# A change to a kernel

A Trainium2 kernel in Tile. Each change is traced through the code before it is run; then its result is given, and at the end why.

## The inputs

From the reference program:

~~~python
D_MODEL = 2048
BATCH = 1
SEQ = 512
DEPTH = 1
D_MIX = D_MODEL
D_LRU = D_MIX // 2
D_RWKV = D_MIX - D_LRU
LRU_HEADS = 4
LRU_HEAD_DIM = D_LRU // LRU_HEADS
CONV_WIDTH = 4
LRU_C = 8.0
RWKV_HEAD_DIM = 64
RWKV_HEADS = D_RWKV // RWKV_HEAD_DIM
W_LORA = 64
A_LORA = 64
G_LORA = 160
RWKV_PROJ_W = 3 * D_RWKV + W_LORA + A_LORA + G_LORA
IN_W = 2 * D_LRU + RWKV_PROJ_W
D_FF = -(-8 * D_MODEL // (3 * 256)) * 256
N_MOD = 6
RMS_EPS = 1e-6
GN_EPS = 64e-5
L2_EPS = 1e-12
kernel_name = "hybrid_rglru_rwkv7_adaln_layer"
_IN_SPLITS = [D_LRU, 2 * D_LRU]
_RWKV_SPLITS = [int(s) for s in np.cumsum([D_RWKV, D_RWKV, D_RWKV, W_LORA, A_LORA])]
_first_inputs = setup_inputs
~~~

The reference program's inputs, by name, type and shape:

~~~text
x: float32 [1, 512, 2048]
c: float32 [1, 2048]
w_ada: float32 [1, 2048, 12288]
b_ada: float32 [1, 12288]
norm_mix_g: float32 [1, 2048]
w_in: float32 [1, 2048, 5408]
conv_w: float32 [1, 4, 1024]
conv_b: float32 [1, 1024]
lru_wa: float32 [1, 4, 256, 256]
lru_ba: float32 [1, 1024]
lru_wx: float32 [1, 4, 256, 256]
lru_bx: float32 [1, 1024]
lru_lambda: float32 [1, 1024]
rwkv_mu: float32 [1, 3360]
rwkv_w0: float32 [1, 1024]
rwkv_w2: float32 [1, 64, 1024]
rwkv_a0: float32 [1, 1024]
rwkv_a2: float32 [1, 64, 1024]
rwkv_g2: float32 [1, 160, 1024]
rwkv_k_k: float32 [1, 1024]
rwkv_k_a: float32 [1, 1024]
rwkv_r_k: float32 [1, 16, 64]
rwkv_ln_g: float32 [1, 1024]
rwkv_ln_b: float32 [1, 1024]
w_out: float32 [1, 2048, 2048]
norm_ffn_g: float32 [1, 2048]
w_gu: float32 [1, 2048, 11264]
w_down: float32 [1, 5632, 2048]
final_norm_g: float32 [2048]
~~~

## The kernel

This version passes the check below. Parts that the changes do not touch are left out, as marked.

~~~python
from contextlib import ExitStack
import numpy as np
import concourse.bass as bass
import concourse.tile as tile
from concourse import mybir
F32 = mybir.dt.float32
BF16 = mybir.dt.bfloat16
F32R = mybir.dt.float32r
AF = mybir.ActivationFunctionType
ALU = mybir.AluOpType
AX = mybir.AxisListType
PSUM = bass.MemoryType.PSUM
DRAM = bass.MemoryType.DRAM
P = 128
S = 512
D = 2048
KT = D // P
D_LRU = 1024
D_FF = 5632
FT = D_FF // P
NPAIR = 8
NCH = 8
C = 64
# ... lines 24 to 55 left out
def _constants():
# ... lines 57 to 66 left out
    con[:, _COFF["xinit"]:][:, :P] = (
        np.arange(32)[None, :, None] == 8 * np.arange(4)[None, None, :] + r).reshape(P, P)
# ... lines 69 to 72 left out
class Layer:
    def __init__(self, ctx, tc, ins, out):
        self.ctx, self.tc, self.nc, self.i, self.out = ctx, tc, tc.nc, ins, out
    def vec(self, name, j=0):
        o = _VOFF[name] + j
        return self.vecs[:, o:o + 1]
# ... lines 79 to 81 left out
    def ps(self, tag):
        return self.psum.tile([P, S], F32, tag=tag, name=f"ps_{tag}", bufs=self.psb[tag])
    def split_into(self, hi, lo, src):
        nc = self.nc
        nc.scalar.copy(out=hi, in_=src)
        nc.vector.tensor_tensor(out=lo, in0=src, in1=hi.bitcast(F32), op=ALU.subtract)
    def open_weights(self, ctx, name, cols, raw, split):
        self.wp = ctx.enter_context(self.tc.tile_pool(name=name, bufs=2))
        self.wc, self.wb = cols, (raw, split)
    def load_split(self, src, n):
        raw = self.wp.tile([P, self.wc], F32, tag="raw", name="wraw", bufs=self.wb[0])
        self.nc.sync.dma_start(out=raw[:, :n], in_=src)
        hi = self.wp.tile([P, self.wc], F32R, tag="whi", name="whi", bufs=self.wb[1])
        lo = self.wp.tile([P, self.wc], F32R, tag="wlo", name="wlo", bufs=self.wb[1])
        with self.tc.high_priority():
            self.split_into(hi[:, :n], lo[:, :n], raw[:, :n])
        return hi, lo
    def mm3(self, ps, w, x, start, stop):
        mm = self.nc.tensor.matmul
        mm(ps, lhsT=w[0], rhs=x[0], start=start, stop=False)
        mm(ps, lhsT=w[0], rhs=x[1], start=False, stop=False)
        self.pe = mm(ps, lhsT=w[1], rhs=x[0], start=False, stop=stop).ins
    def gemm_steps(self, ps, src, acts):
        nk = len(acts)
        kp = self.wc // P
        for k0 in range(0, nk, kp):
            kn = min(kp, nk - k0)
            hi, lo = self.load_split(src[:, k0 * P:(k0 + kn) * P], kn * P)
            for k in range(kn):
                sl = slice(k * P, (k + 1) * P)
                self.mm3(ps, (hi[:, sl], lo[:, sl]), acts[k0 + k], k0 + k == 0, k0 + k == nk - 1)
                yield
    def gemm(self, *args):
        for _ in self.gemm_steps(*args):
            pass
    def weave(self, streams, filler):
        t = 0.0
        live = [[g, 0.0, None] for g in streams]
        fcond = None
        while live:
            for st in live:
                if st[1] <= t and (st[2] is None or st[2]()):
                    try:
                        with self.tc.issue_after(self.pe):
                            dur, lat, st[2] = next(st[0])
                        t += dur
                        st[1] = t + lat
                    except StopIteration:
                        live.remove(st)
                    break
            else:
                if filler is not None and (fcond is None or fcond()):
                    try:
                        fcond = next(filler)
                        t += 0.65
                    except StopIteration:
                        filler = None
                else:
                    t = min(st[1] for st in live if st[2] is None or st[2]())
    def mod_pair(self, j):
# ... lines 142 to 149 left out
        nc.vector.tensor_tensor(out=self.mod[:, j:j + 17:16], in0=part, in1=self.vecs[:, o:o + 17:16],
                                op=ALU.add)
    def mod_steps(self, js, pool, tags):
        nc = self.nc
        n = len(js)
        part = self.small.tile([P, n, 4], F32, tag="adaparts", name="adaparts", bufs=1)
        for h in range(4):
            sl = slice(h * S, (h + 1) * S)
            cb = pool.tile([P, S], F32, tag=tags[0], name="cbq", bufs=tags[1])
            nc.sync.dma_start(out=cb, in_=self.csilu[:, sl].to_broadcast([P, S]))
            for m, j in enumerate(js):
                t = pool.tile([P, S], F32, tag=tags[2], name="adaq", bufs=tags[3])
                nc.sync.dma_start(out=t, in_=self.i["w_ada"][j, :, sl])
                nc.vector.scalar_tensor_tensor(out=t, in0=t, scalar=1.0, in1=cb, op0=ALU.mult,
                                               op1=ALU.mult, accum_out=part[:, m, h:h + 1])
                yield
        dst = self.mod[:, js[0]:js[0] + n]
        nc.vector.tensor_reduce(out=dst, in_=part, op=ALU.add, axis=AX.X)
        o = _VOFF["b_ada"] + js[0]
        nc.vector.tensor_tensor(out=dst, in0=dst, in1=self.vecs[:, o:o + n], op=ALU.add)
    def mod_cols(self, *args):
        for _ in self.mod_steps(*args):
            pass
    def mod_scale(self, col, sc, g):
        self.nc.vector.scalar_tensor_tensor(
            out=col, in0=self.mod[:, sc:sc + 1], scalar=1.0, in1=g, op0=ALU.add, op1=ALU.mult)
    def square(self, acc, x, k, pool):
        if k == 0:
            self.nc.scalar.activation(out=acc, in_=x, func=AF.Square)
        else:
            t = pool.tile([P, S], F32, tag="ft", name="sqt", bufs=2)
            self.nc.scalar.activation(out=t, in_=x, func=AF.Square)
            self.nc.vector.tensor_tensor(out=acc, in0=acc, in1=t, op=ALU.add)
    def norm(self, acc, tag):
        nc = self.nc
        ps = self.ps(tag)
        for j in range(4):
            nc.tensor.matmul(ps[:, j:j + 1], lhsT=acc[:, j * P:(j + 1) * P], rhs=self.ones[:, 0:1],
                             start=True, stop=True)
        t = self.small.tile([P, 4], F32, tag="rstd", name="rstd", bufs=1)
        nc.scalar.activation(out=t, in_=ps[:, 0:4], func=AF.Sqrt, scale=1.0 / D, bias=self.eps[:, 0:1])
        nc.vector.reciprocal(out=t, in_=t)
        ps = self.ps(tag)
        for j in range(4):
            sl = slice(j * P, (j + 1) * P)
            nc.vector.tensor_scalar(out=acc[:, sl], in0=self.con("ident"), scalar1=t[:, j:j + 1],
# ... lines 196 to 220 stand in the diff
        self.y = [None] * 16
        self.ydram = [self.dram.tile([P, S], F32, name=f"y{j}") for j in range(16)]
        self.cons = self.const.tile([P, NCON], F32, name="cons")
        self.vecs = self.const.tile([P, NVEC], F32, name="vecs")
        self.mod = self.const.tile([P, 96], F32, name="mod")
        self.cols = self.const.tile([P, 32], F32, name="cols")
        self.eps = self.const.tile([P, 2], F32, name="eps")
        self.ones = self.const.tile([P, P], F32, name="ones")
        nc.gpsimd.memset(self.ones, 1.0)
        nc.gpsimd.memset(self.eps[:, 0:1], RMS_EPS)
        nc.gpsimd.memset(self.eps[:, 1:2], GN_EPS)
        self.after_project = None
        self.mixing()
        self.channel()
    def open_ada(self, ctx):
        self.ada = ctx.enter_context(self.tc.tile_pool(name="ada", bufs=2))
        self.cbc = self.ada.tile([P, D], F32, name="cbc", tag="cbc", bufs=1)
    def load_c(self):
# ... lines 239 to 241 left out
        for j in range(4):
            sl = slice(j * S, (j + 1) * S)
            ps = self.ps("mm")
            nc.tensor.matmul(ps, lhsT=self.ones[0:1, :], rhs=row[:, sl], start=True, stop=True)
            nc.scalar.activation(out=self.cbc[:, sl], in_=ps, func=AF.Silu)
    def mixing(self):
        nc, tc, i = self.nc, self.tc, self.i
        rctx = self.ctx.enter_context(ExitStack())
        self.mix_setup(rctx)
        with ExitStack() as ctx:
            self.open_ada(ctx)
            with tc.tile_pool(name="xs", bufs=1) as xs:
                self.rpool = xs
                xt = [xs.tile([P, S], F32, name=f"x{k}") for k in range(KT)]
                acc = xs.tile([P, S], F32, name="sqacc")
                for k in range(KT):
                    nc.sync.dma_start(out=xt[k], in_=i["x"][:, k])
                    self.square(acc, xt[k], k, xs)
# ... lines 260 to 264 left out
                nc.vector.tensor_scalar(out=self.omm, in0=self.vecs[:, o:o + 27], scalar1=-1.0, scalar2=1.0,
                                        op0=ALU.mult, op1=ALU.add)
                rstd = acc
                nc.scalar.copy(out=rstd, in_=self.norm(acc, "mm"))
                self.h = []
                ps7 = [self.ps(t) for t in ("mm", "mm", "gr", "gr", "st", "ch", "ch")]
                more = [i["w_in2"][0]] + [i["w_in1"][m] for m in range(3)]
                part = [xs.tile([P, S], F32, name=f"part{e}") for e in range(4)]
                def quarter(e, q, tag="y"):
# ... lines 274 to 276 left out
                    hi, lo = self.load_split(more[e][:, q * S:(q + 1) * S], S)
                    for k in range(4):
                        sl = slice(k * P, (k + 1) * P)
                        self.mm3(ps, (hi[:, sl], lo[:, sl]), self.h[4 * q + k], q + k == 0, k == 3)
                    if q < 3:
                        nc.scalar.copy(out=part[e], in_=ps)
                    return ps
                for k in range(KT):
                    self.mod_pair(k)
                    if k == 5:
# ... lines 287 to 293 stand in the diff
                        for m in range(n):
                            sl = slice(m * P, (m + 1) * P)
                            self.mm3(ps7[4 * z + m], (hi[:, sl], lo[:, sl]), self.h[k], k == 0, k == KT - 1)
                    if k % 4 == 3 and k < KT - 1:
                        for e in range(4):
                            quarter(e, k // 4)
                for m in range(3):
                    self.lora_act(m, ps7[m], xs)
                kvr = [self.mix(ps7[3 + m], m, 0) for m in range(3)]
                u1 = quarter(0, 3)
                kvr1 = [self.mix(quarter(1 + m, 3, "mm"), m, 1) for m in range(3)]
# ... lines 305 to 308 left out
    def rwkv_weave(self, kvr0, kvr1, u0):
# ... lines 310 to 312 left out
        self.done = {"main": 0, "built": 0, "inv": 0, "chunks": 0, "out": 0, "gate": 0}
        done = self.done
        def kvr(pr):
            new = []
            for m in range(3):
                ps = self.ps("mm")
                yield from self.gemm_steps(ps, i["w_in1"][3 * pr - 3 + m], self.h)
                if done["built"] < 2 * (pr - 1):
                    yield lambda: done["built"] >= 2 * (pr - 1)
                new.append(self.mix(ps, m, pr))
            self.kvr.append(new)
        def filler():
            for _ in self.lru_conv(0, u0):
                pass
            yield from self.lru_gelu(0, self.rw, ("t4", "t5", 1))
            yield from self.lru_gates(0)
            self.lru_out(0)
            for pr in range(2, NPAIR):
                j = pr // 2
                if pr % 2 == 0:
                    yield from self.lru_conv(j)
                    yield from kvr(pr)
                    yield from self.lru_gates(j)
                else:
                    yield from kvr(pr)
# ... lines 338 to 344 stand in the diff
            yield from self.project(self.ya, 1, "mm")
        def mods():
            for j in range(32, 64 + 4, 16):
                for _ in self.mod_steps(range(j, min(j + 16, 64 + 4)), self.rw, ("cbq", 1, "adaq", 2)):
                    yield 0, MODLAT[j // 16 - 2], None
                done["gate"] = 1
        def mains():
            for pr in range(NPAIR):
                yield 0, 0, lambda: done["built"] >= 2 * pr and len(self.kvr) > pr and done["out"] >= pr - 1
                yield from self.rwkv_main(pr)
        def halves(hf):
            for pr in range(NPAIR):
                yield 0, 0, lambda: (done["main"] > pr and done["built"] == 2 * pr + hf
                                     and done["chunks"] >= NCH * (pr - 1) + 4 * hf + 4)
                yield from self.rwkv_half(pr, hf)
        def chains():
            for pr in range(NPAIR):
                yield 0, 0, lambda: done["inv"] > 2 * pr
                yield from self.rwkv_chain(pr)
        self.filler = filler()
        self.weave([chains(), halves(0), halves(1), mains(), mods()], self.filler)
    def load_y(self, k, pool, fp=None):
        t = self.y[k]
        if t is None:
            if fp is None:
                t = self.wp.tile([P, self.wc], F32, tag="raw", name="yraw", bufs=self.wb[0])[:, :S]
# ... lines 371 to 378 stand in the diff
        for m in range(KT):
            p = self.ps(tags[m % len(tags)])
            yield from self.gemm_steps(p, self.i["w_out"][half, m], ys)
            self.nc.vector.scalar_tensor_tensor(
                out=self.x1[m], in0=p, scalar=self.mod[:, 32 + m:33 + m], in1=self.x1[m],
                op0=ALU.mult, op1=ALU.add)
            if self.after_project is not None:
                self.after_project(m)
    def mix_setup(self, ctx):
        nc = self.nc
        self.mx = ctx.enter_context(self.tc.tile_pool(name="mix", bufs=1))
# ... lines 390 to 394 left out
    def shift_mix(self, ps, mu, j, tag, pool=None):
        nc = self.nc
        t = (pool or self.mx).tile([P, S], F32, tag=tag, name=f"mix_{tag}", bufs=2)
        muc = self.vec(mu, j)
        o = _VOFF[mu] + j - _VOFF["mu_lora"]
        nc.scalar.activation(out=t, in_=ps, func=AF.Identity, scale=self.omm[:, o:o + 1])
        nc.vector.scalar_tensor_tensor(out=t[:, 1:], in0=ps[:, :S - 1], scalar=muc, in1=t[:, 1:],
                                       op0=ALU.mult, op1=ALU.add)
        return t
    def rwkv_setup(self, ctx):
        nc, tc = self.nc, self.tc
        self.rw = ctx.enter_context(tc.tile_pool(name="rw", bufs=1))
# ... lines 407 to 412 left out
        for nm in ("b", "k", "a", "bt", "v", "xt"):
# ... lines 414 to 417 left out
    def lora_act(self, m, ps, pool):
        nc = self.nc
        t = self.shift_mix(ps, "mu_lora", m, "ft", pool)
# ... lines 421 to 423 left out
        mv = pool.tile([P, S], F32, tag="lo", name="lora_mv", bufs=1)
        if m == 0:
            wr, ar = slice(0, 64), slice(64, 128)
            nc.scalar.activation(out=t[wr], in_=t[wr], func=AF.Tanh)
            moves = [(self.lw, wr, ar, 1), (self.la, ar, wr, 1)]
        else:
            nc.scalar.activation(out=t, in_=t, func=AF.Sigmoid)
            nc.scalar.copy(out=self.ls[0:32], in_=t[0:32])
            g = slice(96, 128)
            moves = [(self.ls, g, slice(32, 64), 0), (self.ls, g, slice(64, 96), 1)]
        for d, src, dst, low in moves:
            if d is not self.ls or not low:
                nc.scalar.copy(out=d[src], in_=t[src])
            if low:
                nc.vector.tensor_tensor(out=t[src], in0=t[src], in1=d[src].bitcast(F32), op=ALU.subtract)
            nc.sync.dma_start(out=mv[dst], in_=t[src])
            nc.scalar.copy(out=d[dst], in_=mv[dst])
    def full(self, tag, bufs=1):
        return self.rw.tile([P, S], F32, tag=tag, name=f"rw_{tag}", bufs=bufs)
    def rwkv_main(self, pr):
        nc, rw, full = self.nc, self.rw, self.full
        mm = nc.tensor.matmul
        tt, stt = nc.vector.tensor_tensor, nc.vector.scalar_tensor_tensor
        k, v, r = self.kvr[pr]
        raw = full("t3")[:, :256]
        nc.sync.dma_start(out=raw, in_=self.i["lora_w"][pr][:, :256])
        whi, wlo = (rw.tile([P, 256], F32R, tag="lw" + n, name="rw_lw" + n) for n in "hl")
        self.split_into(whi, wlo, raw)
        yield 0, 3.5, None
        def lora(ps, j, x):
            rows, cols = slice(64 * j, 64 * j + 64), slice(j * P, j * P + P)
            mm(ps, lhsT=whi[:, cols], rhs=x, start=True, stop=False)
            mm(ps, lhsT=wlo[rows, cols], rhs=x[rows], start=False, stop=True)
        ps = self.ps("st")
        lora(ps, 0, self.lw)
        sg = full("t1")
        nc.scalar.activation(out=sg, in_=ps, func=AF.Sigmoid, bias=self.vec("rwkv_w0", pr))
        ps = self.ps("gr")
        lora(ps, 1, self.la)
        a = full("a")
        nc.scalar.activation(out=a, in_=ps, func=AF.Sigmoid, bias=self.vec("rwkv_a0", pr))
        yield 0.86, LM1, None
        cum = full("t2")
        nc.vector.tensor_tensor_scan(out=cum, data0=self.keep, data1=sg, initial=0.0,
                                     op0=ALU.mult, op1=ALU.add)
# ... lines 469 to 477 left out
        nc.scalar.activation(out=kk, in_=k, func=AF.Identity, scale=self.vec("rwkv_k_k", pr))
        sq = full("t1")
        nc.scalar.activation(out=sq, in_=kk, func=AF.Square)
        ps = self.ps("st")
        mm(ps, lhsT=self.con("bones"), rhs=sq, start=True, stop=True)
        ss = full("t2")
# ... lines 484 to 487 left out
        stt(out=q, in0=q, scalar=-0.5, in1=ss, op0=ALU.mult, op1=ALU.mult)
        stt(out=kk, in0=q, scalar=1.5, in1=kk, op0=ALU.add, op1=ALU.mult)
        tt(out=kk, in0=kk, in1=rn, op=ALU.mult)
        ka1 = full("t1")
        nc.vector.tensor_scalar(out=ka1, in0=a, scalar1=-1.0, scalar2=self.vec("rwkv_k_a", pr),
                                op0=ALU.add, op1=ALU.mult)
        stt(out=k, in0=ka1, scalar=1.0, in1=k, op0=ALU.add, op1=ALU.mult)
        rk = full("t2")
        stt(out=rk, in0=r, scalar=self.vec("rwkv_r_k", pr), in1=k, op0=ALU.mult, op1=ALU.mult)
        yield 0.85, LM2, None
        ps = self.ps("st")
        mm(ps, lhsT=self.con("bones"), rhs=rk, start=True, stop=True)
        bv = full("bv", 2)
        tt(out=bv, in0=v, in1=ps, op=ALU.mult)
        tt(out=a, in0=a, in1=kk, op=ALU.mult)
        self.pairs.append((k, v, r, kk, a, pb, pi, pcs, bv, []))
        self.done["main"] += 1
        yield 0.85, LM3, None
    def rwkv_half(self, pr, hf):
        nc, rw = self.nc, self.rw
        mm = nc.tensor.matmul
        tt, stt = nc.vector.tensor_tensor, nc.vector.scalar_tensor_tensor
# ... lines 510 to 515 left out
        stt(out=ar[:, :, :C], in0=pb[:, 4 * hf:4 * hf + 4, :C], scalar=-1.0, in1=half(kk, hf),
            op0=ALU.mult, op1=ALU.mult)
        tt(out=ar[:, :, C:], in0=pb[:, 4 * hf:4 * hf + 4, 1:], in1=half(r, hf), op=ALU.mult)
        for g in range(2):
            rows, cols = slice(g * C, g * C + C), slice(g * C, g * C + C)
# ... lines 521 to 525 left out
        pv = self.ps("st").rearrange("p (c x) -> p c x", x=P)
# ... lines 527 to 531 left out
        for g in range(2):
            rows, cols = slice(g * C, g * C + C), slice(g * C, g * C + C)
            nc.scalar.copy(out=bvv[rows, :, cols], in_=pv[rows, :, :C])
        ps = self.ps("gr")
# ... lines 536 to 539 left out
        tt(out=gb, in0=pv, in1=gm.unsqueeze(1).to_broadcast([P, 4, P]), op=ALU.mult)
# ... lines 541 to 543 left out
        stt(out=d, in0=gb[:, :, 32:64], scalar=self.m01[:, 1:2], in1=d, op0=ALU.mult, op1=ALU.add)
        ps = self.ps("gr")
# ... lines 546 to 548 left out
        for g in range(2):
            rows, cols = slice(g * C, g * C + C), slice(g * C, g * C + C)
# ... lines 551 to 553 left out
        tt(out=rkt, in0=pv[:, :, C:], in1=gm[:, C:].unsqueeze(1).to_broadcast([P, 4, C]), op=ALU.mult)
# ... lines 555 to 557 left out
            ps = self.ps("st")
# ... lines 559 to 569 left out
    def rwkv_chain(self, pr):
        nc, rw, full = self.nc, self.rw, self.full
        mm = nc.tensor.matmul
        tt, stt = nc.vector.tensor_tensor, nc.vector.scalar_tensor_tensor
        pcs, bv, parts = self.pairs[pr][-3:]
        lw = self.i["lora_w"][pr]
        def small(tag, bufs=2):
# ... lines 577 to 580 left out
        raw = small("w", 1)
        nc.sync.dma_start(out=raw, in_=lw[:, 256:384])
        nc.scalar.copy(out=ws, in_=raw)
        tt(out=ws[32:64], in0=raw[32:64], in1=ws[32:64].bitcast(F32), op=ALU.subtract)
        yps = self.ps("y")
        sbd = None
        for c in range(NCH):
# ... lines 588 to 591 left out
            ba, bt, bvv, xt = (self.bd[n][hf][:, cc] for n in ("a", "bt", "v", "xt"))
            ps = self.ps("ch")[:, :P]
# ... lines 594 to 599 left out
            ps = self.ps("ch")[:, :P]
# ... lines 601 to 606 left out
                ps = self.ps("ch")[:, :P]
# ... lines 608 to 628 left out
        ps = self.ps("ch")
        mm(ps, lhsT=self.con("bones"), rhs=q, start=True, stop=True)
# ... lines 631 to 634 left out
        stt(out=q, in0=ps, scalar=self.eps[:, 1:2], in1=q, op0=ALU.add, op1=ALU.mult)
        nc.vector.tensor_scalar(out=q, in0=q, scalar1=-0.5, scalar2=1.5, op0=ALU.mult, op1=ALU.add)
        stt(out=y, in0=yps, scalar=self.vec("rwkv_ln_g", pr), in1=rn, op0=ALU.mult, op1=ALU.mult)
        tt(out=y, in0=y, in1=q, op=ALU.mult)
        stt(out=y, in0=y, scalar=self.vec("rwkv_ln_b", pr), in1=bv, op0=ALU.add, op1=ALU.add)
        ps = self.ps("ch")
        mm(ps, lhsT=wg, rhs=self.lg, start=True, stop=False)
        mm(ps, lhsT=ws, rhs=self.ls, start=False, stop=True)
        tt(out=y, in0=y, in1=ps, op=ALU.mult)
# ... lines 644 to 646 left out
    def inverse(self, hf, dg, gb):
        nc, rw = self.nc, self.rw
        mm = nc.tensor.matmul
        tt = nc.vector.tensor_tensor
        at = rw.tile([P, 32, 32], F32, tag=f"at{hf}", name="rw_at")
# ... lines 652 to 656 left out
        for s in range(31):
# ... lines 658 to 660 left out
            tt(out=x[:, s + 1:, :j], in0=x[:, s + 1:, :j], in1=pr[:, :n, :j], op=ALU.add)
        xn = rw.tile([P, 32, 4], F32, tag=f"at{hf}", name="rw_xn")
# ... lines 663 to 666 left out
        xt = self.bd["xt"][hf]
        for g in range(4):
            rows = slice(g * 32, g * 32 + 32)
            nc.gpsimd.tensor_scalar(out=xt[rows, :, rows], in0=xs[rows], scalar1=1.0,
                                    scalar2=None, op0=ALU.mult)
        yield 0, INVLAT, None
        ps = self.ps("gr").rearrange("p (c x) -> p c x", x=P)
        for c in range(4):
            for g in range(2):
                q0, q1 = slice(g * C, g * C + 32), slice(g * C + 32, g * C + C)
                mm(ps[q1, c, :32], lhsT=gb[q0, c, 32:C], rhs=xn[q0, :, c], start=True, stop=True)
        rt = rw.tile([P, 4, 32], F32, tag=f"x{hf}", name="rw_rt")
        for g in range(2):
            q1 = slice(g * C + 32, g * C + C)
            nc.scalar.copy(out=rt[q1], in_=ps[q1, :, :32])
        yield 0.43, HOP, None
        ps = self.ps("gr").rearrange("p (c x) -> p c x", x=P)
        for c in range(4):
            for g in range(2):
                q0, q1 = slice(g * C, g * C + 32), slice(g * C + 32, g * C + C)
                mm(ps[q0, c, :32], lhsT=rt[q1, c, :], rhs=xs[q1, c, :], start=True, stop=True)
        for g in range(2):
            q0, q1 = slice(g * C, g * C + 32), slice(g * C + 32, g * C + C)
            nc.scalar.copy(out=xt[q0, :, q1], in_=ps[q0, :, :32])
        yield 0.43, 1.4, None
        self.done["inv"] += 1
    def lru_setup(self, ctx):
        nc = self.nc
        self.lp = ctx.enter_context(self.tc.tile_pool(name="lru", bufs=2))
# ... lines 696 to 699 left out
        ts, tt = nc.vector.tensor_scalar, nc.vector.tensor_tensor
        ts(out=n, in0=lam, scalar1=-1.0, scalar2=None, op0=ALU.mult)
        tt(out=e, in0=lam, in1=n, op=ALU.min)
        nc.scalar.activation(out=e, in_=e, func=AF.Exp)
        ts(out=d, in0=e, scalar1=2.0, scalar2=None, op0=ALU.add)
        nc.vector.reciprocal(out=d, in_=d)
        tt(out=z, in0=e, in1=d, op=ALU.mult)
        tt(out=q, in0=z, in1=z, op=ALU.mult)
        nterm = 9
        ts(out=s, in0=q, scalar1=2.0 / (2 * nterm - 1), scalar2=2.0 / (2 * nterm - 3),
           op0=ALU.mult, op1=ALU.add)
        for j in range(nterm - 3, -1, -1):
            tt(out=s, in0=s, in1=q, op=ALU.mult)
            ts(out=s, in0=s, scalar1=2.0 / (2 * j + 1), scalar2=None, op0=ALU.add)
        tt(out=s, in0=s, in1=z, op=ALU.mult)
        ts(out=n, in0=n, scalar1=0.0, scalar2=None, op0=ALU.max)
        tt(out=s, in0=s, in1=n, op=ALU.add)
# ... lines 717 to 719 left out
    def lru_conv(self, j, pss=None):
        nc, lp = self.nc, self.lp
        stt = nc.vector.scalar_tensor_tensor
        act = nc.scalar.activation
        us, uh = self.lru_u = [], []
        for m in range(2):
# ... lines 726 to 728 left out
            else:
                ps = self.ps("mm")
                yield from self.gemm_steps(ps, self.i["w_in2"][4 * j + m - 1], self.h)
            u = lp.tile([P, S], F32, tag="u", name="lru_u", bufs=2)
            act(out=u, in_=ps, func=AF.Identity, scale=self.vec("conv_w", 4 * ct + 3),
                bias=self.vec("conv_b", ct))
            for d in (1, 2, 3):
                stt(out=u[:, d:], in0=ps[:, :S - d], scalar=self.vec("conv_w", 4 * ct + 3 - d),
                    in1=u[:, d:], op0=ALU.mult, op1=ALU.add)
            hi = lp.tile([P, S], F32R, tag="uhi", name="lru_uhi", bufs=2)
            lo = lp.tile([P, S], F32R, tag="ulo", name="lru_ulo", bufs=2)
            self.split_into(hi, lo, u)
            us.append(u)
            uh.append((hi, lo))
    def lru_gates(self, j):
        nc, lp = self.nc, self.lp
        tt, stt = nc.vector.tensor_tensor, nc.vector.scalar_tensor_tensor
# ... lines 746 to 749 left out
        for m in range(2):
            ct = 2 * j + m
            for g in range(2):
                ps = self.ps("mm")
                for k in range(2):
                    sl = slice(k * 256 + m * P, k * 256 + (m + 1) * P)
                    self.mm3(ps, (wg[g][0][:, sl], wg[g][1][:, sl]), uh[k], k == 0, k == 1)
                    yield
                t = lp.tile([P, S], F32, tag=f"g{g}", name=f"lru_g{g}", bufs=2 - g)
                act(out=t, in_=ps, func=AF.Sigmoid, bias=self.vec(("lru_ba", "lru_bx")[g], ct))
                g2[g].append(t)
        self.lru_y = g2[0]
        for m in range(2):
# ... lines 763 to 768 left out
            stt(out=th, in0=r, scalar=1.0, in1=th, op0=ALU.add, op1=ALU.mult)
            act(out=th, in_=th, func=AF.Sqrt)
            nc.gpsimd.memset(th[:, 0:1], 1.0)
            tt(out=ig, in0=ig, in1=us[m], op=ALU.mult)
            tt(out=ig, in0=ig, in1=th, op=ALU.mult)
            nc.vector.tensor_tensor_scan(out=r, data0=a, data1=ig, initial=0.0, op0=ALU.mult, op1=ALU.add)
    def lru_gelu(self, j, pool, tags):
        self.lru_g = []
        for m in range(2):
            ps = self.ps("mm")
            yield from self.gemm_steps(ps, self.i["w_in2"][4 * j + m + 1], self.h)
            t = pool.tile([P, S], F32, tag=tags[m], name="lru_ge", bufs=tags[2])
            self.nc.scalar.activation(out=t, in_=ps, func=AF.Gelu_apprx_tanh)
            self.lru_g.append(t)
    def lru_out(self, j):
        nc = self.nc
        for m in range(2):
            r = self.lru_y[m]
            nc.vector.tensor_tensor(out=r, in0=r, in1=self.lru_g[m], op=ALU.mult)
            if j < 3:
                nc.sync.dma_start(out=self.ydram[2 * j + m], in_=r)
            else:
# ... lines 791 to 857 stand in the diff
def _pack(inp):
    a = {n: np.asarray(v) for n, v in inp.items()}
    col = lambda v: np.ascontiguousarray(np.asarray(v).reshape(-1, P).T)
    o = {}
    o["x"] = np.ascontiguousarray(a["x"][0].T.reshape(KT, P, S).transpose(1, 0, 2))
    o["c"] = np.ascontiguousarray(a["c"])
    o["w_ada"] = np.ascontiguousarray(a["w_ada"][0].T).reshape(96, P, D)
    w = a["w_in"][0]
    lru, gate, rwkv = w[:, :1024], w[:, 1024:2048], w[:, 2048:]
    rr, kk, vv = rwkv[:, :1024], rwkv[:, 1024:2048], rwkv[:, 2048:3072]
    lo = rwkv[:, 3072:]
    tile_of = lambda m, j: m[:, j * P:(j + 1) * P]
    first = [lo[:, 0:128], lo[:, 128:256], lo[:, 160:288]] + [tile_of(m, 0) for m in (kk, vv, rr)] + [
        tile_of(lru, 0)]
    o["w_in0"] = np.ascontiguousarray(np.concatenate(first, axis=1).reshape(KT, P, 896))
    o["w_in1"] = _tiles(np.concatenate([tile_of(m, j) for j in range(1, 8) for m in (kk, vv, rr)], axis=1))
    o["w_in2"] = _tiles(np.concatenate(
        [tile_of(m, 2 * j + z) for j in range(4) for m in (lru, gate) for z in range(2)][1:], axis=1))
    lw = np.stack([a["lru_wa"][0], a["lru_wx"][0]], axis=1)
    o["lru_w"] = np.ascontiguousarray(lw.reshape(4, 2, 2, P, 256).transpose(0, 1, 3, 2, 4)).reshape(4, 2, P, 512)
    z = np.zeros((4, P, 1024), np.float32)
    for h in range(2):
        z[0, 64 * h:64 * h + 64] = a["rwkv_w2"][0]
        z[1, 64 * h:64 * h + 64] = a["rwkv_a2"][0]
    for h in range(1, 4):
        z[2, 32 * h:32 * h + 32] = a["rwkv_g2"][0][128:]
    z[3] = a["rwkv_g2"][0][:128]
    o["lora_w"] = np.ascontiguousarray(z.reshape(4, P, 8, P).transpose(2, 1, 0, 3)).reshape(8, P, 512)
    wo = a["w_out"][0]
    o["w_out"] = np.stack([_tiles(wo[1024:]), _tiles(wo[:1024])])
# ... lines 888 to 895 stand in the diff
    v["conv_w"] = np.ascontiguousarray(a["conv_w"][0].T.reshape(8, P, 4).transpose(0, 2, 1))
    ml = mu[3072:]
    v["mu_lora"] = np.concatenate([ml[0:128], ml[128:256], ml[160:288]])
    v["mu_r"], v["mu_k"], v["mu_v"] = mu[:1024], mu[1024:2048], mu[2048:3072]
    o["vecs"] = np.ascontiguousarray(np.concatenate([col(v[n]) for n, _ in _VEC], axis=1))
    o["cons"] = _constants()
    return o
def kernel(**inputs):
    import concourse.bacc as bacc
    from concourse.bass_utils import run_bass_kernel_spmd
    arrays = _pack(inputs)
    nc = bacc.Bacc("TRN2", target_bir_lowering=False, num_devices=1)
    ins = {n: nc.dram_tensor(f"in_{n}", a.shape, F32, kind="ExternalInput").ap() for n, a in arrays.items()}
    out = nc.dram_tensor("out_y", (P, KT, S), F32, kind="ExternalOutput").ap()
    with tile.TileContext(nc) as tc, ExitStack() as ctx:
        Layer(ctx, tc, ins, out).run()
    r = run_bass_kernel_spmd(nc, [{f"in_{n}": a for n, a in arrays.items()}], core_ids=[0])
    y = np.asarray(r.results[0]["out_y"]).reshape(P, KT, S)
    return np.ascontiguousarray(y.transpose(1, 0, 2).reshape(D, S).T).reshape(1, S, D)
~~~

## The check

Each version is built for the chip and then run in the instruction-level simulator with its race detector on. The run must end, and the outputs must be finite and agree with the reference within bounds. A version can fail by a data race, a semaphore race, a deadlock, NaN or inf, wrong values, a read of memory that it has not written, or a refusal by the build. The simulator fills memory that was never written with NaN and refuses most reads of bytes that still belong to an earlier tile. Tile gives a tile its slot at its first write; tiles of one tag take their slots in the order in which the code first writes them, while other ready work may be reordered; a deadlock over slots is found when the kernel is built.

## Change 1, to the kernel above

~~~diff
--- before.py
+++ after.py
@@ -196,25 +196,28 @@
                                     scalar2=None, op0=ALU.mult)
             nc.tensor.matmul(ps[:, sl], lhsT=self.ones, rhs=acc[:, sl], start=True, stop=True)
         return ps
-    def modulate(self, x, col, rstd, sh, lo=None):
+    def quad_view(self, k, name, dtype):
+        if k % 4 == 0:
+            self.quad[name] = self.big.tile([P, 4, S], dtype, tag="h", name=name)
+        return self.quad[name][:, k % 4]
+    def modulate(self, k, x, col, rstd, sh):
         nc = self.nc
         t = self.rpool.tile([P, S], F32, tag="ft", name="modt", bufs=2)
         nc.vector.scalar_tensor_tensor(out=t, in0=x, scalar=col, in1=rstd, op0=ALU.mult, op1=ALU.mult)
-        hi = self.big.tile([P, S], F32R, tag="h", name="hhi")
-        if lo is None:
-            lo = self.big.tile([P, S], F32R, tag="h", name="hlo")
+        hi, lo = self.quad_view(k, "hhi", F32R), self.quad_view(k, "hlo", F32R)
         nc.scalar.activation(out=hi, in_=t, func=AF.Identity, bias=sh)
-        self.last = nc.vector.scalar_tensor_tensor(out=lo, in0=t, scalar=sh, in1=hi.bitcast(F32),
-                                                   op0=ALU.add, op1=ALU.subtract).ins
+        nc.vector.scalar_tensor_tensor(out=lo, in0=t, scalar=sh, in1=hi.bitcast(F32),
+                                       op0=ALU.add, op1=ALU.subtract)
         return hi, lo
     def run(self):
         nc, tc, ctx = self.nc, self.tc, self.ctx
         i = self.i
         self.const = ctx.enter_context(tc.tile_pool(name="const", bufs=1))
         self.small = ctx.enter_context(tc.tile_pool(name="small", bufs=2))
-        self.big = ctx.enter_context(tc.tile_pool(name="big", bufs=32))
-        self.open_weights(ctx, "wm", 512, 3, 3)
-        self.wm = self.wp
+        self.big = ctx.enter_context(tc.tile_pool(name="big", bufs=8))
+        self.quad = {}
+        self.wmctx = ExitStack()
+        self.open_weights(self.wmctx, "wm", 512, 3, 3)
         self.psum = ctx.enter_context(tc.tile_pool(name="psum", bufs=1, space=PSUM))
         self.dram = ctx.enter_context(tc.tile_pool(name="ydram", bufs=1, space=DRAM))
         self.psb = {"mm": 2, "st": 1, "gr": 2, "ch": 2, "y": 1}
@@ -287,7 +290,7 @@
                         self.csilu = self.dram.tile([1, D], F32, name="csilu")
                         nc.sync.dma_start(out=self.csilu, in_=self.cbc[0:1, :])
                     self.mod_scale(self.cols[:, k:k + 1], 16 + k, self.vec("norm_mix_g", k))
-                    self.h.append(self.modulate(xt[k], self.cols[:, k:k + 1], rstd, self.mod[:, k:k + 1]))
+                    self.h.append(self.modulate(k, xt[k], self.cols[:, k:k + 1], rstd, self.mod[:, k:k + 1]))
                     for z in range(2):
                         n = 4 - z
                         hi, lo = self.load_split(i["w_in0"][k][:, z * S:z * S + n * P], n * P)
@@ -338,7 +341,11 @@
                     yield from self.lru_gelu(j, self.lp, ("u", "u", 2))
                     self.lru_out(j)
             self.ya = [self.load_y(k, self.big) for k in range(8)]
-            self.x1 = [self.big.tile([P, S], F32, tag="h", name="x1") for k in range(KT)]
+            self.x1, self.x1q = [], []
+            for k in range(KT):
+                self.x1.append(self.quad_view(k, "x1", F32))
+                if k % 4 == 0:
+                    self.x1q.append(self.quad["x1"])
             for k in range(KT):
                 nc.sync.dma_start(out=self.x1[k], in_=i["x"][:, k])
             yield lambda: done["gate"]
@@ -371,8 +378,11 @@
             else:
                 t = fp.tile([P, S], F32, tag="ft", name="yraw", bufs=2)
             self.nc.sync.dma_start(out=t, in_=self.ydram[k])
-        hi = pool.tile([P, S], F32R, tag="h", name="yhi")
-        lo = pool.tile([P, S], F32R, tag="h", name="ylo")
+        if pool is self.big:
+            hi, lo = self.quad_view(k, "yhi", F32R), self.quad_view(k, "ylo", F32R)
+        else:
+            hi = pool.tile([P, S], F32R, tag="h", name="yhi")
+            lo = pool.tile([P, S], F32R, tag="h", name="ylo")
         self.split_into(hi, lo, t)
         return hi, lo
     def project(self, ys, half, *tags):
@@ -791,67 +801,272 @@
                 self.y[2 * j + m] = r
     def channel(self):
         nc, tc, i = self.nc, self.tc, self.i
-        stt, tt = nc.vector.scalar_tensor_tensor, nc.vector.tensor_tensor
-        act = nc.scalar.activation
+        stt = nc.vector.scalar_tensor_tensor
         ctx = self.ctx
-        yp = ctx.enter_context(tc.tile_pool(name="yb", bufs=16))
-        fp = ctx.enter_context(tc.tile_pool(name="fp", bufs=2))
-        self.rpool = fp
+        self.wmctx.close()
+        self.open_weights(ctx, "wf", 1024, 10, 3)
+        self.fq = fq = ctx.enter_context(tc.tile_pool(name="fq", bufs=2))
+        self.acc = acc = fq.tile([P, S], F32, name="sqacc", bufs=1)
+        self.x1d = [self.dram.tile([P, S], F32, name=f"x1d{m}") for m in range(KT)]
         tags = ("mm", "st", "gr")
-        nps = [0]
         xt = self.x1
-        def ps():
-            nps[0] += 1
-            return self.ps(tags[nps[0] % 3])
-        acc = fp.tile([P, S], F32, name="sqacc", bufs=1)
-        yb = [self.load_y(k, yp, fp) for k in range(8, 16)]
-        for _ in self.filler:
-            pass
-        self.after_project = lambda m: self.square(acc, xt[m], m, fp)
-        mods = self.mod_steps(range(64 + 4, 80), fp, ("ft", 2, "shi", FT // 4))
-        for n, _ in enumerate(self.project(yb, 0, *tags)):
-            if n % 2 == 0:
-                next(mods, 0)
-        for _ in mods:
-            pass
-        self.open_weights(ctx, "wf", 1024, 2, 3)
+        with ExitStack() as pctx:
+            yp = pctx.enter_context(tc.tile_pool(name="yb", bufs=16))
+            fp = pctx.enter_context(tc.tile_pool(name="fp", bufs=2))
+            yb = [self.load_y(k, yp, fp) for k in range(8, 16)]
+            for _ in self.filler:
+                pass
+            def done(m):
+                self.square(acc, xt[m], m, fp)
+                nc.sync.dma_start(out=self.x1d[m], in_=xt[m])
+            self.after_project = done
+            mods = self.mod_steps(range(64 + 4, 80), fp, ("ft", 2, "ad", 4))
+            for n, _ in enumerate(self.project(yb, 0, *tags)):
+                if n % 2 == 0:
+                    next(mods, 0)
+            for _ in mods:
+                pass
         for k in range(KT):
             self.mod_scale(self.cols[:, 16 + k:17 + k], 64 + k, self.vec("norm_ffn_g", k))
         rstd = self.norm(acc, "ch")
-        h = [self.modulate(xt[k], self.cols[:, 16 + k:17 + k], rstd, self.mod[:, 48 + k:49 + k],
-                           yp.tile([P, S], F32R, tag="h", name="hlo")) for k in range(KT)]
-        last = self.last
-        NC = 4
-        FC = FT // NC
-        for cf in range(NC):
-            s = []
-            for f in range(FC):
-                m = cf * FC + f
-                pg, pu = ps(), ps()
-                self.gemm(pg, i["w_gu"][2 * m], h)
-                self.gemm(pu, i["w_gu"][2 * m + 1], h)
-                t = fp.tile([P, S], F32, tag="ft", name="sil", bufs=2)
-                act(out=t, in_=pg, func=AF.Silu)
-                tt(out=t, in0=t, in1=pu, op=ALU.mult)
-                hi = fp.tile([P, S], F32R, tag="shi", name="shi", bufs=FC)
-                lo = fp.tile([P, S], F32R, tag="slo", name="slo", bufs=FC)
-                self.split_into(hi, lo, t)
-                s.append((hi, lo))
-            if cf == 0:
-                with self.tc.issue_after(last):
-                    self.mod_cols(range(80, 96), self.wm, ("raw", 3, "raw", 3))
-            for m in range(KT):
-                p = ps()
-                self.gemm(p, i["w_down"][cf, m], s)
-                stt(out=xt[m], in0=p, scalar=self.mod[:, 80 + m:81 + m], in1=xt[m],
-                    op0=ALU.mult, op1=ALU.add)
-                if cf == NC - 1:
-                    self.square(acc, xt[m], m, fp)
+        self.cp = ctx.enter_context(tc.tile_pool(name="cp", bufs=6))
+        self.ev = ctx.enter_context(tc.tile_pool(name="ev", bufs=2))
+        chunks = [(0, 8), (16, 7), (30, 7)]
+        self.sd, where = {}, {}
+        for c, (base, n) in enumerate(chunks):
+            for e in range(2):
+                for j in range(2):
+                    w = min(4, n - 4 * j)
+                    t = self.sd[c, e, j] = self.dram.tile([P, w, S], F32, name=f"s{c}{e}{j}")
+                    for z in range(w):
+                        where[base + e * n + 4 * j + z] = t[:, z]
+        quads = [self.x1q[q] for q in range(4)]
+        def modulate(q, side):
+            sl = slice(side * 256, side * 256 + 256)
+            for z in range(4):
+                k = 4 * q + z
+                v = quads[q][:, z, sl]
+                stt(out=v, in0=v, scalar=self.cols[:, 16 + k:17 + k], in1=rstd[:, sl],
+                    op0=ALU.mult, op1=ALU.mult)
+                nc.scalar.activation(out=v, in_=v, func=AF.Identity, bias=self.mod[:, 48 + k:49 + k])
+        def view(q, side):
+            return quads[q][:, :, side * 256:side * 256 + 256]
+        pool_tt = nc.gpsimd.tensor_tensor
+        s1 = []
+        def from_h(p):
+            if p == 1:
+                modulate(0, 0)
+                modulate(1, 0)
+                return [view(0, 0), view(1, 0)]
+            if p == 2:
+                modulate(2, 0)
+                modulate(3, 0)
+                return [view(2, 0), view(3, 0)]
+            if p == 6:
+                for j in range(2):
+                    modulate(j, 1)
+                    modulate(2 + j, 1)
+                    t = self.staging()
+                    pool_tt(out=t, in0=view(j, 1), in1=view(2 + j, 1), op=ALU.subtract)
+                    pool_tt(out=view(j, 1), in0=view(j, 0), in1=view(j, 1), op=ALU.subtract)
+                    pool_tt(out=view(j, 0), in0=t, in1=view(j, 0), op=ALU.subtract)
+                    s1.append(t)
+                return [view(0, 0), view(1, 0)]
+            if p == 5:
+                return s1
+            if p == 7:
+                for j in range(2):
+                    pool_tt(out=view(2 + j, 0), in0=view(2 + j, 0), in1=view(j, 0), op=ALU.add)
+                return [view(0, 1), view(1, 1)]
+            return [view(2, p == 4), view(3, p == 4)]
+        def from_s(c):
+            n = chunks[c][1]
+            kept = []
+            def load(e, side, j):
+                t = self.staging()[:, :min(4, n - 4 * j)]
+                nc.sync.dma_start(out=t, in_=self.sd[c, e, j][:, :, side * 256:side * 256 + 256])
+                return t
+            def get(p):
+                if p == 5:
+                    return kept
+                r = []
+                for j in range(2):
+                    if p in (1, 2, 4):
+                        r.append(load(p != 1, p == 4, j))
+                    elif p == 6:
+                        t, u = load(0, 1, j), load(1, 1, j)
+                        pool_tt(out=t, in0=t, in1=u, op=ALU.subtract)
+                        u = load(0, 0, j)
+                        pool_tt(out=u, in0=t, in1=u, op=ALU.subtract)
+                        kept.append(t)
+                        r.append(u)
+                        v = load(1, 0, j)
+                        pool_tt(out=v, in0=v, in1=u, op=ALU.add)
+                        nc.sync.dma_start(out=self.s4[j][:, :v.shape[1]], in_=v)
+                    elif p == 7:
+                        t, u = load(0, 0, j), load(0, 1, j)
+                        pool_tt(out=t, in0=t, in1=u, op=ALU.subtract)
+                        r.append(t)
+                    else:
+                        t = self.staging()[:, :min(4, n - 4 * j)]
+                        nc.sync.dma_start(out=t, in_=self.s4[j][:, :t.shape[1]])
+                        r.append(t)
+                return r
+            return get
+        self.s4 = [self.dram.tile([P, 4, 256], F32, name=f"s4{j}") for j in range(2)]
+        def gu_end(m, g, u):
+            nc.scalar.activation(out=g, in_=g, func=AF.Silu)
+            nc.vector.tensor_tensor(out=g, in0=g, in1=u, op=ALU.mult)
+            nc.sync.dma_start(out=where[m], in_=g)
+        last = {}
+        def down_end(c):
+            def end(m, g, u):
+                for t, k in ((g, m), (u, m + 8)):
+                    x = fq.tile([P, S], F32, tag="x1", name="x1t", bufs=2)
+                    nc.sync.dma_start(out=x, in_=self.x1d[k])
+                    stt(out=x, in0=t, scalar=self.mod[:, 80 + k:81 + k], in1=x, op0=ALU.mult, op1=ALU.add)
+                    if c == len(chunks) - 1:
+                        self.square(acc, x, k, fq)
+                        last[k] = x
+                    if c < len(chunks) - 1 or m < 7:
+                        nc.sync.dma_start(out=self.x1d[k], in_=x)
+            return end
+        def gu_src(m):
+            a, b = i["w_gu"][2 * m], i["w_gu"][2 * m + 1]
+            return a[:, :1024], b[:, :1024], a[:, 1024:], b[:, 1024:]
+        def down_src(c):
+            base, n = chunks[c]
+            lo, mid, hi = base * P, (base + n) * P, (base + 2 * n) * P
+            def src(m):
+                a, b = i["w_down"][m], i["w_down"][m + 8]
+                return a[:, lo:mid], b[:, lo:mid], a[:, mid:hi], b[:, mid:hi]
+            return src
+        stages = [dict(n=8, count=FT, src=gu_src, get=from_h, end=gu_end, ops={})]
+        for c in range(len(chunks)):
+            stages.append(dict(n=chunks[c][1], count=8, src=down_src(c), get=from_s(c), end=down_end(c), ops={}))
+        mods = self.mod_steps(range(80, 96), fq, ("ft", 2, "x1", 2))
+        self.ngroup = 0
+        order = (1, 2, 6, 5, 7, 4, 3)
+        g0, g1 = self.group(stages[0], 0), self.group(stages[0], 1)
+        for p in order[:-1]:
+            self.operands(stages[0], p)
+            next(g0)
+            next(g1)
+        self.operands(stages[0], 3)
+        for _ in g0:
+            pass
+        held = g1
+        for z, st in enumerate(stages):
+            nxt = stages[z + 1] if z + 1 < len(stages) else None
+            for m in range(2 if z == 0 else 0, st["count"]):
+                g = self.group(st, m)
+                final = m == st["count"] - 1
+                for p in order[:-1]:
+                    next(g)
+                    if p == 1:
+                        for _ in held:
+                            pass
+                        if m == 0 and z:
+                            self.operands(st, 3)
+                    if final and nxt is not None:
+                        self.operands(nxt, p)
+                    if z == 0 and m >= 4 and p in (6, 4):
+                        next(mods, 0)
+                held = g
+        for _ in mods:
+            pass
+        for q in range(4):
+            for k in range(4 * q, 4 * q + 4):
+                v = self.quad_view(k, "xend", F32)
+                if k not in (7, 15):
+                    nc.sync.dma_start(out=v, in_=self.x1d[k])
+                    last[k] = v
+        for _ in held:
+            pass
         rstd = self.norm(acc, "ch")
-        for k in range(KT):
-            stt(out=xt[k], in0=xt[k], scalar=self.vec("final_norm_g", k), in1=rstd,
+        for k in (7, 15, *[k for k in range(KT) if k not in (7, 15)]):
+            stt(out=last[k], in0=last[k], scalar=self.vec("final_norm_g", k), in1=rstd,
                 op0=ALU.mult, op1=ALU.mult)
-            nc.sync.dma_start(out=self.out[:, k], in_=xt[k])
+            nc.sync.dma_start(out=self.out[:, k], in_=last[k])
+    def staging(self):
+        t = self.wp.tile([P, self.wc], F32, tag="raw", name="stage", bufs=self.wb[0])
+        return t.rearrange("p (k n) -> p k n", n=256)
+    def operands(self, stage, p):
+        at = {1: 0, 2: 2, 6: 4, 5: 6, 7: 8, 4: 10, 3: 12}[p]
+        out = []
+        for j, src in enumerate(stage["get"](p)):
+            if 4 <= at + j < 10:
+                t = self.cp.tile([P, 4, S], F32R, tag="c", name="comb")
+            else:
+                t = self.big.tile([P, 4, S], F32R, tag="h", name="comb")
+            n = src.shape[1]
+            t = t.rearrange("p k n -> p (k n)").rearrange("p (h k n) -> p h k n", h=2, n=256)
+            self.split_into(t[:, 0, :n], t[:, 1, :n], src)
+            out.append(t)
+        stage["ops"][p] = out
+    def group(self, stage, m):
+        nc, tc = self.nc, self.tc
+        tt, pool_tt = nc.vector.tensor_tensor, nc.gpsimd.tensor_tensor
+        n = stage["n"]
+        N = n * P
+        par = self.ngroup % 2
+        self.ngroup += 1
+        raw = []
+        for src in stage["src"](m):
+            t = self.wp.tile([P, self.wc], F32, tag="raw", name="wraw", bufs=self.wb[0])[:, :N]
+            raw.append(t)
+        for z in (0, 2, 1, 3):
+            nc.sync.dma_start(out=raw[z], in_=stage["src"](m)[z])
+        b11, b12, b21, b22 = raw
+        def product(ps, p, w, start):
+            with tc.high_priority():
+                hi = self.wp.tile([P, self.wc], F32R, tag="whi", name="whi", bufs=self.wb[1])
+                lo = self.wp.tile([P, self.wc], F32R, tag="wlo", name="wlo", bufs=self.wb[1])
+                self.split_into(hi[:, :N], lo[:, :N], w)
+            ops = stage["ops"][p]
+            for k in range(n):
+                sl = slice(k * P, k * P + P)
+                o = ops[k // 4]
+                self.mm3(ps, (hi[:, sl], lo[:, sl]), (o[:, 0, k % 4], o[:, 1, k % 4]), start and k == 0, k == n - 1)
+        def copy(ps, tag):
+            t = self.ev.tile([P, 256], F32, tag=tag, name="ev_" + tag, bufs=1)
+            nc.scalar.copy(out=t, in_=ps)
+            return t
+        g = self.ev.tile([P, S], F32, tag="g", name="ev_g")
+        u = self.ev.tile([P, S], F32, tag="u", name="ev_u")
+        r1 = self.ps("mm")[:, :256]
+        product(r1, 1, b11, True)
+        a = copy(r1, "a")
+        yield
+        r2 = self.ps("gr")[:, :256]
+        product(r2, 2, b21, True)
+        tt(out=g[:, :256], in0=r2, in1=a, op=ALU.add)
+        yield
+        with tc.high_priority():
+            pool_tt(out=b11, in0=b11, in1=b12, op=ALU.add)
+            t2 = self.wp.tile([P, self.wc], F32, tag="t2", name="t2", bufs=1)[:, :N]
+            tt(out=t2, in0=b11, in1=b22, op=ALU.add)
+        product(r1, 6, t2, False)
+        with tc.high_priority():
+            tt(out=b21, in0=t2, in1=b21, op=ALU.add)
+        b = copy(r1, "b")
+        yield
+        r4 = self.ps(("st", "y")[par])[:, :256]
+        product(r4, 5, b11, True)
+        yield
+        with tc.high_priority():
+            pool_tt(out=b12, in0=b12, in1=b22, op=ALU.add)
+        product(r1, 7, b12, False)
+        c = copy(r1, "c")
+        tt(out=u[:, 256:], in0=r4, in1=c, op=ALU.subtract)
+        yield
+        r3 = self.ps("ch")[:, :256]
+        product(r3, 4, b21, True)
+        tt(out=g[:, 256:], in0=r3, in1=c, op=ALU.add)
+        yield
+        product(r4, 3, b22, False)
+        tt(out=u[:, :256], in0=r4, in1=b, op=ALU.subtract)
+        stage["end"](m, g, u)
 def _tiles(w, mt=None):
     k, m = w.shape
     return np.ascontiguousarray(w.reshape(k // P, P, m // P, P).transpose(2, 1, 0, 3)).reshape(m // P, P, k)
@@ -888,8 +1103,7 @@
     g = a["w_gu"][0]
     gu = _tiles(g).reshape(2, FT, P, D)
     o["w_gu"] = np.ascontiguousarray(gu.transpose(1, 0, 2, 3)).reshape(2 * FT, P, D)
-    wd = a["w_down"][0]
-    o["w_down"] = np.stack([_tiles(wd[c * 1408:(c + 1) * 1408]) for c in range(4)])
+    o["w_down"] = _tiles(a["w_down"][0])
     mu = a["rwkv_mu"][0]
     v = {n: a[n][0] for n, _ in _VEC if n in a and n != "final_norm_g"}
     v["final_norm_g"] = a["final_norm_g"]
~~~

### Trace

1. The hunks, in order.
 - `quad_view` makes [P, 4, S] tiles under tag "h" of `big`. `modulate` takes k and writes views of the "hhi" and "hlo" quads.
 - `run`: `big` goes from 32 slots of 2 KiB to 8 slots of 8 KiB; pool `wm` moves into its own `wmctx`.
 - `mixing`: the call passes k.
 - Filler: x1 becomes four quads, kept in `self.x1q`.
 - `load_y`: ya becomes "yhi"/"ylo" quads when the pool is `big`.
 - `channel`: `wm` is closed; `wf` (raw 10, whi 3, wlo 3, 1024 columns) and `fq` open; x1 is saved in DRAM tiles `x1d`; a seven-product scheme replaces the gate/up and down matmuls; pools `cp` (6 slots) and `ev` open.
 - New methods `staging`, `operands`, `group`; `w_down` is packed whole.

2. `big` in mixing. `if k % 4 == 0` makes a new quad: k = 0 makes hhi and hlo, k = 4, 8 and 12 repeat it, giving 8 tiles in 8 slots. `self.quad[name][:, k % 4]` is written by ScalarE (hi) and VectorE (lo) before the matmuls of that k read it. The old pool had 32 × 2 KiB = 64 KiB and the new one has 8 × 8 KiB = 64 KiB, so this part closes.

3. `big` at the filler's end. `load_y(k, self.big)` for k = 0..7 makes yhi and ylo at k = 0 and k = 4: 4 tiles. The x1 loop makes 4 more at k = 0, 4, 8, 12. All eight follow the last use of `self.h`, so the eight h quads can be released. Eight tiles meet eight slots.

4. Does closing `wm` while the filler is alive leave a stale tile? `self.wmctx.close()` precedes `for _ in self.filler`. `gemm_steps` yields between k values and keeps `hi, lo` in local variables. If the weave stops inside a block of four, the next `mm3` reads weights of a closed pool. Where the weave stops depends on latencies such as `LM1` and `INVLAT`, whose values are left out. This stays possible, not shown. A later block loads from `wf` with n = 512, which fits in 1024 columns.

5. Algebra. In tokens × K form, A11 is `view(0..1, 0)`, A12 `view(2..3, 0)`, A21 `view(0..1, 1)`, A22 `view(2..3, 1)`. The code forms S1 = A21−A22, S2 = S1−A11, S3 = A11−A21, S4 = A12+S2; T1 = B11+B12, T2 = T1+B22, T3 = B12+B22, T4 = T2+B21. This is the Winograd form with the sign of A's second column, of B12 and B21, and of C's second column flipped.
 - C11 = P1+P2, matching `g[:, :256]`.
 - C21 = P1+P6+P7+P4, matching `g[:, 256:]`, where `c` is r1 after P7.
 - C12 = P5+P3−(P1+P6), matching `r4 - b`.
 - C22 = P5−(P1+P6+P7), matching `r4 - c`, read before P3 is added.
 The values are right.

6. PSUM flags. r1 takes P1 with start=True, then P6 and P7 with start False, all in one bank. The Trainium skill's PSUM page says a matmul without `first_mm` adds where the bits are set, and P1 set the same 256 columns. r4 does the same with P5 and P3. `gpsimd` reads and writes only SBUF tiles here: b11, b12, b22, quads and staging. As far as the PSUM page goes, this closes.

7. Raw slots at the start of stage 0. g0 and g1 take 4 raws each, and `from_h(6)` takes two staging tiles for `s1`: 4 + 4 + 2 = 10, equal to `wf`'s 10. `s1` is read by `operands(…, 5)`, whose sources need no further raw slot. This closes with nothing to spare.

8. PSUM slot of `rstd`. `norm(acc, "ch")` leaves a "ch" tile read by every `modulate`, the last at p = 6. r3 also uses "ch", at p = 4, and "ch" has two slots. g0 can have the other and g1 this one after p = 6. It closes.

9. Operand slots. `at = {1: 0, 2: 2, 6: 4, 5: 6, 7: 8, 4: 10, 3: 12}[p]` and `if 4 <= at + j < 10` send p = 6, 5, 7 (six tiles) to `cp`, which has six slots. p = 1, 2, 4, 3 (eight tiles) go to `big` under tag "h". A stage therefore fills all 14 slots by itself. Stage 0 must also hold the x1 quads that it reads. Can the fill finish? Count `big` in the order `(1, 2, 6, 5, 7, 4, 3)`:
 - After the projection: ya's four slots are free, x1 quads q0..q3 hold the other four.
 - p = 1: two tiles, 6 live. p = 2: two tiles, 8 live.
 - p = 6 and 5: tiles in `cp`; all quads still needed.
 - p = 7: `view(2 + j, 0)` becomes S4; `view(0, 1), view(1, 1)` are split into `cp`. That is the last read of q0 and q1. 6 live.
 - p = 4: sources `view(2, 1)` and `view(3, 1)`; the two new "h" tiles take q0's and q1's slots. 8 live: p1 ×2, p2 ×2, p4 ×2, q2, q3.
 - p = 3: `return [view(2, p == 4), view(3, p == 4)]` gives `view(2, 0)` and `view(3, 0)`. `t = self.big.tile([P, 4, S], F32R, tag="h", name="comb")` needs a ninth slot at the first write inside `split_into(t[:, 0, :n], t[:, 1, :n], src)`.

10. Can one of the eight be released before that write? q2 is the source of this very split, so its release waits for the ScalarE copy and the VectorE subtract that write the new tile. q3 is the source of the next split, whose tile is behind this one in tag order. The p1, p2 and p4 tiles are in `stage["ops"]` and are read by `product` in groups 2 to 43 of stage 0.

11. Could scheduling run those groups ahead? Group 0's final `product(r4, 3, b22, False)` needs the p = 3 tile, and group 0 then calls `gu_end`. Later groups need r4 under the two tags ("st", "y"), one slot each, by parity. Group 2 needs the "st" slot that group 0 holds until P3 is done, and its r4 tile follows in tag order. So group 2 cannot pass P5, and the p4 tiles stay held; group 43, which reads p1 and p2, cannot start. The wait is a closed cycle: the p = 3 tile waits for a slot, every slot waits for readers, and those readers wait for the p = 3 tile.

12. Later stages for comparison: their sources are staging tiles in `wf`, and p = 3 is made after `for _ in held`, when stage 0's p = 3 tiles are finished. Only the fill of stage 0 carries the two extra quads.

13. Space. `big` 64, `wf` 40+12+12+4 = 68, `fq` 10, `cp` 48 and `ev` 11 KiB make 201 KiB, 205824 bytes against about 212992 usable, leaving 7168 for `const` and `small`. The widths `NCON` and `NVEC` are left out. Ones, mod, cols and eps take about 1 KiB, so an overflow is not shown.

14. Weighing. The fill of stage 0 needs nine "h" tiles at once in an eight-slot pool, on every schedule, and that cycle is found when the kernel is built. The closed `wm` pool is only possible and depends on unseen latencies. The forecast is a deadlock over the slots of `big`, met at the p = 3 operand of the first stage.

Verdict before the run: it deadlocks (chance of passing: 6 in 100).

### Result

The version deadlocked.

~~~text
DeadlockException: Deadlock detected!
Tile ev_b_10616 (needed by I-10617, InstTensorCopy from kernel.py::1033) is waiting for a slot of tag 'b' of pool 'ev' (bufs=1); all of that tag's slots are held by ev_b_10582.
Tile comb_10820 (needed by I-10821, InstTensorCopy from kernel.py::86) is waiting for a slot of tag 'h' of pool 'big' (bufs=8); all of that tag's slots are held by comb_10334, comb_10337, comb_10438, comb_10441, comb_10754, comb_10757, x1_8168, x1_8169.
Tile whi_10932 (needed by I-10934, InstTensorCopy from kernel.py::86) is waiting for a slot of tag 'whi' (without tag= or offset=, a tile's tag is its name) of pool 'wf' (bufs=3); all of that tag's slots are held by whi_10723, whi_10826, whi_10899.
Tile wraw_11315 (needed by I-11320, InstDMACopy from kernel.py::1019) is waiting for a slot of tag 'raw' of pool 'wf' (bufs=10); all of that tag's slots are held by wraw_10858, wraw_10859, wraw_10860, wraw_10861, wraw_11086, wraw_11087, wraw_11088, wraw_11089, wraw_11314, wraw_11316.
Tile x1t_21260 (needed by I-21261, InstDMACopy from kernel.py::926) is waiting for a slot of tag 'x1' of pool 'fq' (bufs=2); all of that tag's slots are held by x1t_21027, x1t_21031.
If the tiles on a line above must be live at the same time, raise bufs= for their tag or give some of them another tag.
  line 1124, in kernel: with tile.TileContext(nc) as tc, ExitStack() as ctx:
~~~

## Why change 1 failed

Another version passed the same check. Against the failing version (the hunks that bear on the fault; 2 others are left out):

~~~diff
--- before.py
+++ after.py
@@ -875,10 +875,13 @@
             if p == 5:
                 return s1
             if p == 7:
-                for j in range(2):
-                    pool_tt(out=view(2 + j, 0), in0=view(2 + j, 0), in1=view(j, 0), op=ALU.add)
                 return [view(0, 1), view(1, 1)]
-            return [view(2, p == 4), view(3, p == 4)]
+            if p == 4:
+                return [view(2, 1), view(3, 1)]
+            s4 = [self.staging(), self.staging()]
+            for j in range(2):
+                pool_tt(out=s4[j], in0=view(2 + j, 0), in1=view(j, 0), op=ALU.add)
+            return s4
         def from_s(c):
             n = chunks[c][1]
             kept = []
~~~

The `big` pool has eight tag "h" slots, and the stage 0 fill needs nine tiles at once. When the p = 3 operands are made, the p = 1, 2 and 4 splits hold six slots and the x1 quads q2 and q3 hold two. These are the eight holders printed: six comb tiles plus x1_8168 and x1_8169.

The p = 7 branch adds S4 in place into `view(2 + j, 0)`, and p = 3 returns `view(2, 0)` and `view(3, 0)`. So comb_10820 can be written only by a split that reads q2, which cannot be released before that split; q3 waits for the split behind it. Later groups of stage 0 still read the six comb tiles. The code's slot counts and the message decide this.

The other waits follow, by the code. ev_b_10582 is read only after group 0's P3, which needs the missing operand. The whi, wraw and x1t waits likely queue behind it.

The repair writes S4 into `s4 = [self.staging(), self.staging()]`. Those adds can run once the s1 tiles are freed. They release q0 and q1 for the p = 4 tiles, whose splits then release q2 and q3 for p = 3. This cures the cycle with the same eight slots.

On a chip. The build stops while the instructions are being ordered, so no program exists and nothing reaches a chip.

The trace in hindsight. The forecast was right. Step 9 decided it: two tiles each for p = 1, 2 and 4 plus q2 and q3 make eight, and p = 3 needs a ninth. The message prints those holders. Steps 10 and 11 closed the cycle.



Step 4 rested on left-out latencies and step 13 on the left-out `NCON` and `NVEC`. The build reached slot ordering and reported no space error. The hunk shown leaves alone the closing of `wm` that step 4 doubted, and the passing version was not stopped by it. The algebra of step 5 and the flags of step 6 in the failing form were not run.

To carry over. When operands are built from tiles in the same pool and tag as their results, count slots at each fill step with every source still to be read included. A last result whose source holds the last slot cannot be placed.
